# A change to a kernel

A Trainium2 kernel in Tile. Each change is traced through the code before it is run; then its result is given, and at the end why.

## The inputs

From the reference program:

~~~python
D_MODEL = 1024
BATCH = 1
SEQ = 256
DEPTH = 2
N_HEADS = 16
HEAD_DIM = D_MODEL // N_HEADS
N_KV_HEADS = 4
GROUP = N_HEADS // N_KV_HEADS
ROT_DIM = HEAD_DIM // 4
ROPE_THETA = 500000.0
WINDOW = 128
BLOCK = 128
CONV_WIDTH = D_MODEL
CONV_K = 3
D_FF = -(-8 * D_MODEL // (3 * 256)) * 256
Q_W = N_HEADS * HEAD_DIM
KV_W = N_KV_HEADS * HEAD_DIM
IN_COLS = Q_W + 2 * KV_W + 3 * CONV_WIDTH + 2 * D_MODEL
RMS_EPS = 1e-6
NEG_INF = -1e30
CHUNK = 64
N_A_LAYERS = DEPTH // 2
N_B_LAYERS = DEPTH - N_A_LAYERS
EPS = 1e-6
MA_HEADS = 8
MA_QK = 64
MA_V = D_MODEL // MA_HEADS
MA_CONV = 4
MA_QK_COLS = 2 * MA_HEADS * MA_QK
MA_PROJ = MA_QK_COLS + 2 * D_MODEL + 2 * MA_HEADS
SB_HEADS = 16
SB_DIM = D_MODEL // SB_HEADS
SB_BLOCK = 128
PEER_HEADS = 8
PEER_NKEYS = 128
PEER_EXPERTS = PEER_NKEYS * PEER_NKEYS
PEER_QDIM = 256
PEER_TOPK = 16
PEER_BLOCK = 128
_drawn_inputs = setup_inputs
def setup_inputs(seed=0):
    out = dict(first_inputs(seed))
    for name, value in second_inputs(seed + 1).items():
        if name != "x":
            out[name + "_2"] = value
    return out
def setup_inputs(seed=0):
    import zlib
    import numpy as np
    out = dict(_drawn_inputs(seed))
    spreads = {}
    factors = {'attn_sink': 8.0,
     'ada_b_2': 8.0,
     'norm_mix_g_2': 8.0,
     'norm_ffn_g_2': 8.0,
     'ma_hnorm_g_2': 8.0,
     'kv_ada_b_2': 8.0,
     'kv_norm_g_2': 8.0,
     'k_norm_g_2': 8.0,
     'sb_q_norm_g_2': 8.0}
    for name, (base, spread) in spreads.items():
        noise = np.random.default_rng([zlib.crc32(name.encode()), seed]).standard_normal(out[name].shape)
        drawn = base * np.exp(spread * noise) if base else spread * noise
        out[name] = __import__('jax').numpy.asarray(drawn.astype(out[name].dtype))
    for name, factor in factors.items():
        out[name] = (out[name] * factor).astype(out[name].dtype)
    return out
~~~

## The kernel

This version passes the check below. Parts that the changes do not touch are left out, as marked.

~~~python
from contextlib import ExitStack
import concourse.bass as bass
import concourse.tile as tile
from concourse import mybir
from concourse._compat import with_exitstack
F32 = mybir.dt.float32
BF16 = mybir.dt.bfloat16
F16 = mybir.dt.float16
F32R = mybir.dt.float32r
U32 = mybir.dt.uint32
AF = mybir.ActivationFunctionType
ALU = mybir.AluOpType
AX = mybir.AxisListType
D = 1024
S = 256
NT = 2
KD = D // 128
FF = 2816
KF = FF // 128
EPS = 1e-6
ROOT = 32.0
assert ROOT * ROOT == D
WSCALE = 32768.0
FIRST_HI, FIRST_LO = "aaaa", "vvvv"
FREE, LAST = 4, 6
TG = 32
NG = 128 // TG
AHOLD, HOLD, PACE = 24, 10, 85
NEG = -1e30
def bc(ap, shape):
    return ap.to_broadcast(shape)
class Norm:
    def __init__(self, net, gain, b=None, pool=None, twin=None):
        self.twin = twin
        self.net, self.gain, self.b = net, gain, b
        self.pool = pool or net.hp
        self.sp = net.np
    def prepare(self):
        net = self.net
        if self.b is None:
            self.a = net.np.tile([128, KD], F32, tag="gain", name="gain", bufs=2)
            net.nc.sync.dma_start(self.a, net.d[self.gain[0]][self.gain[1]])
        else:
            self.ab = self.sp.tile([128, D], F32, tag="ab", name="ab")
            net.nc.sync.dma_start(self.ab, self.gain)
        return self
    def begin(self):
        self.h = [self.pool.tile([128, KD, S], F32R, tag=n, name=n) for n in ("hhi", "hlo")]
        if self.b is not None:
            self.xa = [self.sp.tile([128, D], F32, tag=f"xa{t}", name="xa") for t in range(NT)]
        self.r = self.twin.r if self.twin else []
        self.ss = [self.net.sm.tile([128, 2], F32, tag="ss", name="ss") for t in range(NT)]
    def half(self, t, c):
        net, nc = self.net, self.net.nc
        if not hasattr(self, "h"):
            self.begin()
        s = slice(c * 512, (c + 1) * 512)
        if not self.twin:
            junk = net.np.tile([128, 512], BF16, tag="junk", name="junk")
            nc.scalar.activation(junk, net.x[t][:, s], AF.Square, accum_out=self.ss[t][:, c:c + 1])
        if not self.twin and c == 0:
            nc.vector.tensor_scalar(self.ss[t][:, 0:1], self.ss[t][:, 0:1], D * EPS, None, op0=ALU.add)
        if self.b is not None:
            nc.vector.tensor_tensor(self.xa[t][:, s], net.x[t][:, s], self.ab[:, s], op=ALU.mult)
    def finish(self, t, buf=None):
# ... lines 66 to 77 left out
        ps = [pool.tile([128, 4, 128], F32, tag=tag, name="tpx") for _ in range(2)]
# ... lines 79 to 91 left out
    def all(self):
        for t in range(NT):
            for c in range(2):
                self.half(t, c)
            self.finish(t, self.net.np.tile([128, D], F32, tag=("ab", "xa1")[t], name="xr") if self.b is None else None)
        return self.h
class Net:
    def __init__(self, ctx, tc, d):
        self.tc, self.nc, self.d = tc, tc.nc, d
        self.bg, self.calls, self.done, self.hold = [], 0, 0, 0
        self.gate, self.ahead = None, 0
        P = lambda name, bufs, **k: ctx.enter_context(tc.tile_pool(name=name, bufs=bufs, **k))
        self.const = P("const", 1)
        self.dram = P("dram", 1, space=bass.MemoryType.DRAM)
        self.np = P("np", 1)
        self.wraw = P("wraw", 4)
# ... lines 108 to 116 left out
        self.ident = self.const.tile([128, 128], F32, name="ident")
        self.x, self.early = [], []
        for t in range(NT):
            x = self.const.tile([128, D], F32, name=f"x{t}")
# ... lines 121 to 129 left out
        self.iota8 = self.const.tile([128, 16, 8], F16, name="iota8")
        self.iota4 = self.const.tile([128, 128, 4], F16, name="iota4")
        self.eps = self.const.tile([128, 1], F32, name="eps")
        nc.vector.memset(self.eps, EPS)
    def load_iota(self):
        nc, d = self.nc, self.d
        with self.tc.tile_pool(name="iota_f", bufs=1) as p:
            t = p.tile([128, 128], F32, name="iota_f")
            nc.sync.dma_start(t, d["c_iota"])
            nc.vector.tensor_copy(self.iota4, bc(t[:, :, None], [128, 128, 4]))
            nc.vector.tensor_copy(self.iota8, bc(t[:, 0:16, None], [128, 16, 8]))
    def scratch(self, ctx, name):
        self.scr = ctx.enter_context(self.tc.tile_pool(name=f"scr_{name}", bufs=2))
    def load(self, src):
        raw = self.wraw.tile([128, 1024], F32, tag="raw", name="raw")
        self.last_dma = self.nc.sync.dma_start(raw, src)
        return raw
    def split_w(self, src, lo_eng=None):
        nc = self.nc
        raw = self.early.pop(0) if self.early else self.load(src)
        hi = self.whi.tile([128, 1024], F32R, tag="hi", name="whi")
        lo = self.wlo.tile([128, 1024], F32R, tag="lo", name="wlo")
# ... lines 152 to 157 left out
        self.last_lo = lo_eng.tensor_tensor(lo, raw, hi.bitcast(F32), op=ALU.subtract)
        return hi, lo
    def mm3(self, out, lhs, rhs, start, stop):
        nc = self.nc
        nc.tensor.matmul(out, lhsT=lhs[0], rhs=rhs[0], start=start, stop=False)
        nc.tensor.matmul(out, lhsT=lhs[0], rhs=rhs[1], start=False, stop=False)
        return nc.tensor.matmul(out, lhsT=lhs[1], rhs=rhs[0], start=False, stop=stop)
    def mm3_pair(self, outs, lhss, rhss, start, stop):
        for i, (a, b) in enumerate(((0, 0), (0, 1), (1, 0))):
            for out, lhs, rhs in zip(outs, lhss, rhss):
                self.nc.tensor.matmul(out, lhsT=lhs[a], rhs=rhs[b], start=start and i == 0, stop=stop and i == 2)
    def pop(self):
        self.done += 1
        with self.tc.issue_after(self.last_dma.ins):
            self.bg.pop(0)()
    def tick(self):
        self.hold -= 1
        if self.hold >= 0:
            return
        self.calls += 1
        while self.bg and self.done * PACE < self.calls * 48:
            self.pop()
    def form_b(self, wsrc, act, nk=KD, bufs=None):
        w = self.split_w(wsrc)
        self.tick()
        out = self.ps.tile([128, S], F32, tag="mm", name="mmB")
        for k in range(nk):
            self.mm3(out, [v[:, k * 128:(k + 1) * 128] for v in w], [v[:, k, :] for v in act],
                     k == 0, k == nk - 1)
        return out
    def form_a(self, wsrcs, act, evac, n=512):
        ws = [self.split_w(s) for s in wsrcs]
        nk = 2 * len(ws)
        for t in range(NT):
            out = self.ps.tile([128, n], F32, tag="mm", name="mmA")
            for k in range(nk):
                w = ws[k // 2]
                c = (k % 2) * n
                self.mm3(out, [v[:, k, t * 128:(t + 1) * 128] for v in act], [v[:, c:c + n] for v in w],
                         k == 0, k == nk - 1)
            evac(t, out)
    def form_a_stream(self, wsrcs, act, evac, n=512):
        nk = 2 * len(wsrcs)
        outs = [self.ps.tile([128, n], F32, tag="mm", name="mmA") for _ in range(NT)]
        tail = len(wsrcs) - 4
        def mm(j, w, t):
            for kk in range(2):
                k = 2 * j + kk
                self.mm3(outs[t], [v[:, k, t * 128:(t + 1) * 128] for v in act],
                         [v[:, kk * n:kk * n + n] for v in w], k == 0, k == nk - 1)
# ... lines 208 to 218 left out
    def rstd(self, ss, n, scale):
        nc = self.nc
        r = self.sm.tile([128, n], F32, tag="rstd", name="rstd")
        nc.scalar.activation(r, ss, AF.Sqrt, bias=self.eps, scale=scale)
        nc.vector.reciprocal(r, r)
        return r
    def rstd2(self, ss):
        nc = self.nc
        r = self.sm.tile([128, 1], F32, tag="rstd1", name="rstd1", bufs=4)
        root = nc.scalar.activation(r, ss[:, 1:2], AF.Sqrt, bias=ss[:, 0:1])
        nc.vector.reciprocal(r, r)
        return r, root.ins
    def row(self, name, l, dst):
        src = self.d[name]
        n = dst.shape[-1]
        self.nc.sync.dma_start(dst, bass.AP(tensor=src.tensor, offset=src.offset + l * n, ap=[[0, 128], [1, n]]))
    def transpose_split(self, src, hi, lo, t, n=KD, scale=None):
        nc = self.nc
        for g in range(0, n, 4):
            p = self.pt.tile([128, 4, 128], F32, tag="tp", name="tps")
            m = min(4, n - g)
            for j in range(m):
                nc.tensor.transpose(p[:, j, :], src[:, (g + j) * 128:(g + j + 1) * 128], self.ident)
            oh, ol = hi[:, g:g + m, t * 128:(t + 1) * 128], lo[:, g:g + m, t * 128:(t + 1) * 128]
            nc.scalar.copy(oh, p[:, :m])
            nc.vector.tensor_tensor(ol, p[:, :m], oh.bitcast(F32), op=ALU.subtract)
    def post_norm_add(self, wsrcs, act, gname, nxt):
        nc, tc = self.nc, self.tc
        gb = self.scr.tile([128, D], F32, tag="gb", name="gb", bufs=1)
# ... lines 248 to 250 left out
        f = [self.scr.tile([128, D], F32, tag="f", name="f") for _ in range(NT)]
        ss = [self.sm.tile([128, 2], F32, tag="ss2", name="ss2") for _ in range(NT)]
        def evac(c):
            def go(t, out):
                s = slice(c * 512, (c + 1) * 512)
                junk = self.np.tile([128, 512], BF16, tag="junk", name="junk")
# ... lines 257 to 270 left out
            return go
        n = len(wsrcs) // 2
        for c in range(2):
            (self.form_a if n <= 4 else self.form_a_stream)(wsrcs[c * n:(c + 1) * n], act, evac(c))
        self.hold = HOLD
    def vec(self, name, l, n, pool, tag):
        t = pool.tile([128, n], F32, tag=tag, name=tag)
        self.nc.sync.dma_start(t, self.d[name][l])
        return t
    def first_layer(self, l, norm, nxt, setup=None):
        with ExitStack() as ctx:
            self._first_layer(ctx, l, norm, nxt, setup)
    def _first_layer(self, ctx, l, norm, nxt, setup):
        nc, tc, d = self.nc, self.tc, self.d
        self.scratch(ctx, f"f{l}")
        A = ctx.enter_context(tc.tile_pool(name=f"fa{l}", bufs=1))
        c2 = ctx.enter_context(ExitStack())
        A2 = c2.enter_context(tc.tile_pool(name=f"fmid{l}", bufs=1))
        B2 = c2.enter_context(tc.tile_pool(name=f"fmidb{l}", bufs=2))
        c1 = c2.enter_context(ExitStack())
        A1 = c1.enter_context(tc.tile_pool(name=f"fattn{l}", bufs=1))
        B = c1.enter_context(tc.tile_pool(name=f"fattnb{l}", bufs=2))
        h = norm.h
        qk = [A1.tile([128, 20, 64], F32, name=f"qk{t}") for t in range(NT)]
        vt = [[A1.tile([128, 4, 64], F32R, name=f"{n}{t}") for n in ("vthi", "vtlo")] for t in range(NT)]
        def ev_q(c):
            def go(t, out):
                nc.scalar.activation(qk[t][:, 8 * c:8 * c + 8, :], out, AF.Copy, scale=0.125)
            return go
        def ev_kv(t, out):
            nc.scalar.copy(qk[t][:, 16:20, :], out[:, 0:256])
            nc.scalar.copy(vt[t][0], out[:, 256:512])
            nc.vector.tensor_tensor(vt[t][1], out[:, 256:512], vt[t][0].bitcast(F32), op=ALU.subtract)
# ... lines 304 to 306 left out
        self.rope = A1.tile([128, NT, 2, 8], F32, name="rope")
        nc.sync.dma_start(self.rope, d["c_rope"])
        self.band = A1.tile([128, NT, S], F32, name="band")
        nc.sync.dma_start(self.band, d["c_band"])
        cw = self.vec("conv_w", l, 3 * KD, A, "cw")
        sink = A.tile([128, 16], F32, name="sink")
# ... lines 313 to 315 left out
        qT = [A1.tile([128, KD, S], F32R, name=n) for n in ("qThi", "qTlo")]
        kT = [A1.tile([128, 4, S], F32R, name=n) for n in ("kThi", "kTlo")]
        for t in range(NT):
# ... lines 319 to 321 left out
            r = [B.tile([128, 256], F32, tag="e", name=f"r{i}", bufs=6)[:, 0:160].rearrange("p (a b) -> p a b", b=8)
# ... lines 323 to 329 left out
            kd = B.tile([128, 4, 2, 64], F32, tag="pThi", name="kd", bufs=1)
            for i in range(2):
                nc.vector.tensor_copy(kd[:, :, i, :], qk[t][:, 16:20, :])
            for g in range(3):
                p = self.pt.tile([128, 4, 128], F32, tag="tp", name="tpq")
# ... lines 335 to 341 left out
        oT = [A2.tile([128, KD, S], F32R, name=n) for n in ("oThi", "oTlo")]
        def scores(t, g):
            mx = self.sm.tile([128, 4], F32, tag="mx", name="mx")
            nm = self.sm.tile([128, 4], F32, tag="nm", name="nm")
            sk = self.sm.tile([128, 4], F32, tag="sk", name="sk")
            dn = self.sm.tile([128, 4], F32, tag="dn", name="dn")
            scs = []
            sc2 = [self.pa.tile([128, 2, S], F32, tag="sc", name="sc") for j in range(2)]
# ... lines 350 to 354 left out
            for i in range(4):
                e = B.tile([128, S], F32, tag="e", name="e", bufs=6)
# ... lines 357 to 364 left out
        def values(t, g, nm, sk, dn, scs):
# ... lines 366 to 372 left out
            po = self.pa.tile([128, 2, 2, 128], F32, tag="sc", name="po")[0:64]
            for j in range(2):
                p = self.pt.tile([128, 2, 2, 128], F32, tag="tp", name="tpp")
# ... lines 376 to 378 left out
                pT = [B.tile([128, 2, 2, 128], F32R, tag=n, name=n, bufs=1) for n in ("pThi", "pTlo")]
# ... lines 380 to 389 left out
        pend = {}
        for i in range(len(todo) + 1):
            if i < len(todo):
                pend[i] = scores(*todo[i])
            if i:
                t, g = todo[i - 1]
                values(t, g, *pend.pop(i - 1))
        cv = [A2.tile([128, KD, S], F32R, name=n) for n in ("cvhi", "cvlo")]
        wb = d["w_gates"]
        def split(dst, c, src):
            nc.scalar.copy(dst[0][:, c, :], src)
            nc.vector.tensor_tensor(dst[1][:, c, :], src, dst[0][:, c, :].bitcast(F32), op=ALU.subtract)
        self.hold = AHOLD
        for c in range(KD):
            pcc = self.form_b(wb[l, 8 + c], h)
            cc = B2.tile([128, S], F32, tag="cc", name="cc")
            nc.scalar.copy(cc, pcc)
            pcx = self.form_b(wb[l, 16 + c], h)
            u = B2.tile([128, S + 2], F32, tag="u", name="u")
# ... lines 409 to 412 left out
            cn = B2.tile([128, S], F32, tag="cn", name="cn")
# ... lines 414 to 420 left out
        AM = c2.enter_context(tc.tile_pool(name=f"fmix{l}", bufs=1))
        mix = [AM.tile([128, KD, S], F32R, name=n) for n in ("mixhi", "mixlo")]
        for c in range(KD):
            y = []
            for i in range(2):
                pg = self.form_b(wb[l, 24 + 8 * i + c], h)
                th = B2.tile([128, S], F32, tag="th", name="th")
                nc.scalar.activation(th, pg, AF.Sigmoid)
                py = self.form_b(d[("w_ap", "w_cp")[i]][l, c], (oT, cv)[i])
                m = B2.tile([128, S], F32, tag=f"m{i}", name=f"m{i}")
# ... lines 431 to 437 left out
        F_ = ctx.enter_context(tc.tile_pool(name=f"ff{l}", bufs=1))
        BF = ctx.enter_context(tc.tile_pool(name=f"ffb{l}", bufs=2))
        h2 = ffn.h
        fT = [F_.tile([128, KF, S], F32R, name=n) for n in ("fhi", "flo")]
        sgs = [F_.tile([128, 512], F32, name=f"sg{t}") for t in range(NT)]
        def ev_gate(t, out):
            nc.scalar.activation(sgs[t], out, AF.Silu)
        def ev_up(t, out):
            nc.vector.tensor_tensor(sgs[t], sgs[t], out, op=ALU.mult)
            self.transpose_split(sgs[t], fT[0], fT[1], t, 4)
        for name, ev in (("w_gate_a", ev_gate), ("w_up_a", ev_up)):
            self.form_a([d[name][l, j] for j in range(4)], h2, ev)
        for c in range(4, KF):
            pg = self.form_b(d["w_gate"][l, c - 4], h2)
            sg = BF.tile([128, S], F32, tag="sg", name="sg")
# ... lines 453 to 457 left out
    def ada_setup(self, *tags):
        nc, d = self.nc, self.d
        cb = self.np.tile([128, D], F32, tag="xa0", name="cb")
        src = d["c"]
        nc.sync.dma_start(cb, bass.AP(tensor=src.tensor, offset=src.offset, ap=[[0, 128], [1, D]]))
        nc.scalar.activation(cb, cb, AF.Silu)
        self.csilu = cb
        self.ada_tags = tags
    def ada_vec(self, name, l, n):
        nc, d = self.nc, self.d
        col = self.const.tile([128, n], F32, name=f"ada_{name}{l}")
        bias = self.const.tile([128, n], F32, name=f"adab_{name}{l}")
        nc.sync.dma_start(bias, d[name + "_b"][l])
        def go(j):
            w = self.np.tile([128, D], F32, tag=self.ada_tags[j % len(self.ada_tags)], name="adaw")
            nc.sync.dma_start(w, d[name + "_w"][l, j])
            nc.vector.tensor_tensor_reduce(w, w, self.csilu, 1.0, 0.0, op0=ALU.mult, op1=ALU.add,
                                           accum_out=col[:, j:j + 1])
            if j % KD == KD - 1:
                s = slice(j - KD + 1, j + 1)
                nc.vector.tensor_tensor(col[:, s], col[:, s], bias[:, s], op=ALU.add)
        return col, [lambda j=j: go(j) for j in range(n)]
    def rows(self, name, items):
        nc = self.nc
        n = len(items) * KD
        cols = self.const.tile([128, n], F32, name=f"cols_{name}")
        for i, (g, scale) in enumerate(items):
# ... lines 485 to 489 left out
        p = self.pt.tile([128, 4, 128], F32, tag="tp", name="tprow")
        nc.tensor.transpose(p[0:n, 0, :], cols, self.ident)
        r = self.const.tile([n, 128], F32, name=f"rows_{name}")
        nc.scalar.copy(r, p[0:n, 0, :])
        dr = self.dram.tile([n, 128], F32, name=f"rowsd_{name}")
        nc.sync.dma_start(dr, r)
        return [bc(dr[i * KD:(i + 1) * KD, :].rearrange("a b -> (a b)")[None, :], [128, D]) for i in range(len(items))]
    def gated_x(self, t, c, out, gb, pool, nxt, tag="fg"):
        nc = self.nc
        s = slice(c * 512, (c + 1) * 512)
        f = pool.tile([128, 512], F32, tag=tag, name="fg")
        nc.vector.tensor_tensor(f, out, gb, op=ALU.mult)
        nc.vector.tensor_tensor(self.x[t][:, s], self.x[t][:, s], f, op=ALU.add)
        if nxt:
            nxt.half(t, c)
            if c == 1:
                nxt.finish(t)
    def gated_add(self, wsrcs, act, gb, nxt):
        nxt.prepare()
        for c in range(2):
            self.form_a(wsrcs[4 * c:4 * c + 4], act,
                        lambda t, out: self.gated_x(t, c, out, gb[:, c * 512:(c + 1) * 512], self.scr, nxt))
    def mlstm(self, norm, g1, nxt):
        nc, tc, d = self.nc, self.tc, self.d
        with ExitStack() as ctx:
            self.scratch(ctx, "ma")
            A = ctx.enter_context(tc.tile_pool(name="ma", bufs=1))
            B = ctx.enter_context(tc.tile_pool(name="mb", bufs=2))
            gb = A.tile([128, D], F32, name="g1b")
            nc.sync.dma_start(gb, g1)
            cw = A.tile([128, 4 * KD], F32, name="macw")
            nc.sync.dma_start(cw, d["ma_conv_w"])
            hg = A.tile([128, D], F32, name="mahg")
            self.row("ma_hnorm_g", 0, hg)
            bif = A.tile([128, 16], F32, name="mabif")
            self.row("ma_b_if", 0, bif)
            le = A.tile([128, 128], F32, name="le")
            gt = A.tile([128, 128], F32, name="gt")
            mkf = A.tile([128, 128], F32, name="mkf")
# ... lines 529 to 531 left out
            one = A.tile([128, 1], F32, name="one")
            nc.vector.memset(one, 1.0)
            h = norm.h
            va = [A.tile([128, 8, 129], F32, name=f"va{t}") for t in range(NT)]
            for t in range(NT):
                nc.vector.memset(va[t][:, :, 128:129], 1.0)
            def ev_v(c):
                def go(t, out):
                    nc.scalar.copy(va[t][:, 4 * c:4 * c + 4, 0:128], out)
                return go
            self.form_a([d["ma_w_vo"][j] for j in range(4)], h, ev_v(0))
            gates = [A.tile([128, 16], F32, name=f"gates{t}") for t in range(NT)]
            pgt = self.form_b(d["ma_w_if"], h)
            gT = A.tile([16, S], F32, name="gT")
            nc.scalar.copy(gT, pgt[0:16, :])
            pg = self.pa.tile([128, S], F32, tag="sc", name="pg")
# ... lines 548 to 553 left out
            for t in range(NT):
                f = gates[t][:, 8:16]
                e = self.sm.tile([128, 8], F32, tag="e8", name="e8")
# ... lines 557 to 559 left out
                q = A.tile([128, 8], F32, name=f"lf{t}")
                nc.vector.scalar_tensor_tensor(q, f, 0.0, e, op0=ALU.min, op1=ALU.subtract)
                lf.append(q)
            g3 = A.tile([128, 3, 8], F32, name="g3")
            pb = self.pa.tile([128, S], F32, tag="sc", name="pb")
# ... lines 565 to 568 left out
            bs = A.tile([128, 2, 8], F32, name="bs")
            beta = A.tile([8, 1], F32, name="beta")
# ... lines 571 to 575 left out
            p3 = self.pt.tile([128, 4, 128], F32, tag="tp", name="tp3")
            for j in range(3):
                nc.tensor.transpose(p3[0:8, j, :], g3[:, j, :], self.ident)
            s3 = A.tile([8, 3, 128], F32, name="s3")
            nc.vector.tensor_copy(s3, p3[0:8, 0:3, :])
            M = A.tile([8, 2, 128], F32, name="M")
            nc.vector.tensor_tensor_scan(M[:, 0, :], s3[:, 0, :], s3[:, 0, :], 0.0, op0=ALU.max, op1=ALU.max)
            in1 = A.tile([8, 1], F32, name="in1")
# ... lines 584 to 586 left out
            Md = self.dram.tile([8, 2, 128], F32, name="Md")
            nc.sync.dma_start(Md, M)
            Mb = A.tile([128, 8, 2, 128], F32, name="Mb")
            Mm = A.tile([128, 8, 2, 128], F32, name="Mm")
# ... lines 591 to 595 left out
            em = A.tile([128, 2, 8], F32, name="em")
            p4 = self.pt.tile([128, 4, 128], F32, tag="tp", name="tp4")
# ... lines 598 to 601 left out
            qk = [A.tile([128, S], F32, name=f"qkT{c}") for c in range(KD)]
            for c in (0, 4, 1, 5, 2, 6, 3, 7):
                p = self.form_b(d["ma_w_qk"][c], h)
                u = B.tile([128, S + 3], F32, tag="mu", name="mu")
                nc.vector.memset(u[:, 0:3], 0.0)
                nc.scalar.copy(u[:, 3:S + 3], p)
                cn = B.tile([128, S], F32, tag="mcn", name="mcn")
# ... lines 609 to 613 left out
            og = [A.tile([128, D], F32, name=f"og{t}") for t in range(NT)]
            def ev_o(c):
                def go(t, out):
                    s = slice(c * 512, (c + 1) * 512)
                    nc.scalar.activation(og[t][:, s], out, AF.Sigmoid)
                    n_ = num[t][:, 4 * c:4 * c + 4, 0:128]
                    ogv = og[t][:, s].rearrange("p (a b) -> p a b", a=4)
                    nc.vector.tensor_tensor(ogv, ogv, n_, op=ALU.mult)
                    yh, yl = [v[:, 4 * c:4 * c + 4, :] for v in y]
                    self.transpose_split(og[t][:, s], yh, yl, t, 4)
                return go
            self.form_a([d["ma_w_vo"][4 + j] for j in range(4)], h, ev_v(1))
            num = [A.tile([128, 8, 129], F32, name=f"num{t}") for t in range(NT)]
            ss = [A.tile([128, 8], F32, name=f"mss{t}") for t in range(NT)]
            def head(hh):
                r0, c = 64 * (hh % 2), hh // 2
                e = B.tile([128, 3, 128], F32, tag="me", name="me", bufs=4)
                for j, g, m in ((0, 0, Mm[:, hh, 0]), (1, 2, Mb[:, hh, 1]), (2, 1, Mm[:, hh, 1])):
                    nc.scalar.activation(e[:, j, :], m, AF.Exp, bias=g3[:, g, hh:hh + 1], scale=-1.0)
                psx = self.pa.tile([128, 3, 128], F32, tag="sc", name="mps")
# ... lines 634 to 638 left out
                po = self.pt.tile([128, 2, 129], F32, tag="tp", name="mpo")
# ... lines 640 to 642 left out
                for t in range(NT):
                    nc.vector.tensor_copy(num[t][:, hh, :], po[:, t, :])
                    jk = B.tile([128, 128], F32, tag="mjk", name="mjk")
# ... lines 646 to 648 left out
            y = [A.tile([128, KD, S], F32R, name=n) for n in ("myhi", "mylo")]
            for t in range(NT):
                r = self.sm.tile([128, 8], F32, tag="r8", name="r8")
                r2 = self.sm.tile([128, 8], F32, tag="r82", name="r82")
# ... lines 653 to 666 left out
    def shared_kv_sb(self, norm, norm_q, g1, nxt):
        nc, tc, d = self.nc, self.tc, self.d
        with ExitStack() as ctx:
            self.scratch(ctx, "sa")
            A = ctx.enter_context(tc.tile_pool(name="sa", bufs=1))
            B = ctx.enter_context(tc.tile_pool(name="sb", bufs=2))
            gb = A.tile([128, D], F32, name="sg1b")
            nc.sync.dma_start(gb, g1)
            ng = A.tile([128, 2, 64], F32, name="sbng")
            for i, n in enumerate(("sb_q_norm_g", "k_norm_g")):
                self.row(n, 0, ng[:, i, :])
            mk = A.tile([128, 3, 128], BF16, name="smk")
            idb = A.tile([128, 128], BF16, name="idb")
            mkf = A.tile([128, 3, 128], F32, name="smkf")
            tri = A.tile([128, 128], F32R, name="stri")
            neg = A.tile([128, 128], F32, name="sneg")
# ... lines 683 to 688 left out
            vz = [A.tile([128, 16, 2, 64], F32, name=f"svz{t}") for t in range(NT)]
            for t in range(NT):
                nc.gpsimd.memset(vz[t], 0.0)
            hT = [A.tile([128, KD, S], F32, name=n) for n in ("sqT", "skT")]
            def proj_tile(xs, t, which, c):
                x = xs[t][:, 8 * c:8 * c + 8, :]
                jk = B.tile([128, 8, 64], F32, tag="sjk", name="sjk", bufs=1)
                nc.scalar.activation(jk, x, AF.Square)
                ss = self.sm.tile([128, 8], F32, tag="s16", name="s16")
# ... lines 698 to 703 left out
                p = self.pt.tile([128, 4, 128], F32, tag="tp", name="tps")
# ... lines 705 to 707 left out
            xq = [A.tile([128, 16, 64], F32, name=f"sxq{t}") for t in range(NT)]
            xk = [A.tile([128, 16, 64], F32, name=f"sxk{t}") for t in range(NT)]
            def ev_qk(xs, which, c):
                def go(t, out):
                    nc.scalar.copy(xs[t][:, 8 * c:8 * c + 8, :], out)
                    proj_tile(xs, t, which, c)
                return go
            def ev_v(c):
                def go(t, out):
                    o = out.rearrange("p (a b d) -> p a b d", a=4, b=2)
                    for i in range(2):
                        nc.scalar.copy(vz[t][:, 8 * c + i:8 * c + 8:2, i, :], o[:, :, i, :])
                return go
# ... lines 721 to 727 left out
            oT = [A.tile([128, KD, S], F32R, name=n) for n in ("sohi", "solo")]
            tc.keep_in_program_order(nc.scalar.preload_act_table_set("natural_log_exp_and_others"))
            def logits(hh):
                r0, c = 64 * (hh % 2), hh // 2
                q, k = hT[0][r0:r0 + 64, c, :], hT[1][r0:r0 + 64, c, :]
                z = self.pt.tile([128, 3, 128], F32, tag="tp", name="sz")
# ... lines 734 to 736 left out
                e = B.tile([128, 3, 128], F32, tag="se", name="se", bufs=3)
# ... lines 738 to 741 left out
                eh = B.tile([128, 3, 128], F32R, tag="seh", name="seh", bufs=2)
                el = B.tile([128, 3, 128], F32R, tag="sel", name="sel", bufs=2)
# ... lines 744 to 746 left out
            def values(hh, z, e, eh, el, po):
                nc.tensor.matmul(z[:, 1, :], lhsT=neg, rhs=e[:, 2, :], start=False, stop=False, skip_group_check=True)
                nc.tensor.matmul(z, lhsT=tri, rhs=eh, start=False, stop=False, skip_group_check=True)
                nc.tensor.matmul(z, lhsT=tri, rhs=el, start=False, stop=True, skip_group_check=True)
                w = B.tile([128, 3, 128], F32, tag="sw", name="sw", bufs=3)
                last = nc.scalar.activation(w, z, AF.Exp)
                v = [vz[t][:, hh].rearrange("p a b -> p (a b)") for t in range(NT)]
                nc.tensor.matmul(po, lhsT=v[0], rhs=w[:, 0:2, :], start=(hh % 2 == 0), stop=False)
                nc.tensor.matmul(po[:, 128:256], lhsT=v[1], rhs=w[:, 2, :], start=False, stop=(hh % 2 == 1))
                return last
            nxt.prepare()
            acc, ws = [], {}
            def mix(t, j, cs=(0, 1)):
                if not acc:
                    acc.extend([self.ps.tile([128, 512], F32, tag="mm", name="acc") for _ in range(2)] for _ in range(NT))
                if t == 0 and j not in ws:
                    ws[j] = [self.split_w(d["sb_w_out"][4 * c + j]) for c in range(2)]
                for c in cs:
                    for k in range(2):
                        self.mm3(acc[t][c], [v[:, 2 * j + k, t * 128:(t + 1) * 128] for v in oT],
                                 [v[:, k * 512:(k + 1) * 512] for v in ws[j][c]], (j, k) == (0, 0), (j, k) == (3, 1))
# ... lines 768 to 771 left out
            for hh in range(16 + 2):
# ... lines 773 to 775 left out
                if g >= 0:
                    if g % 2 == 0:
                        po = self.pa.tile([128, S], F32, tag="sc", name="spo")
                    last = values(g, *pend.pop(g), po)
                    if g % 2:
                        self.split_act(oT, g // 2, po)
                for go in todo.pop(hh, []):
                    go()
            for hh in sorted(todo):
                for go in todo[hh]:
                    go()
            with tc.issue_after(last.ins):
                nc.scalar.preload_act_table_set("sqrt_and_others")
            for c in range(2):
# ... lines 790 to 795 left out
    def split_act(self, dst, c, src):
        nc = self.nc
        nc.scalar.copy(dst[0][:, c, :], src)
        nc.vector.tensor_tensor(dst[1][:, c, :], src, dst[0][:, c, :].bitcast(F32), op=ALU.subtract)
    def peer(self, l, norm, g2, nxt, shift, out=None):
        nc, tc, d = self.nc, self.tc, self.d
        N1, NA, FIN, GATE, TAIL = 64, 98, 58, 110, 4
        LAG = 128 - NA
        G0, G1 = 32, 90
        with ExitStack() as ctx:
            P = lambda c, name, bufs=1: c.enter_context(tc.tile_pool(name=f"{name}{l}", bufs=bufs))
            h = norm.h
            EA = P(ctx, "pea")
            slots = EA.tile([128, 4, S], F16, name="slots")
            gidx = EA.tile([128, TG], U32, name="gidx")
            dots = EA.tile([128, TG], F32, name="dots")
            gw = EA.tile([TG, 2, 128], F32, name="gw")
            gP = EA.tile([128, 3, TG], BF16, name="gP")
            wI, wP = slots[:, 0:2], slots[:, 2:4]
            AP1 = P(ctx, "pact")
            act1 = AP1.tile([128, N1, S], F32, name="act1")
# ... lines 817 to 819 left out
            def up(c, dst, lo_eng=None):
                w = self.split_w(d["peer_u"][l, c], lo_eng=lo_eng)
                p = self.pa.tile([128, S - TG], F32, tag="sc", name="pA")
                for k in range(KD):
                    mm = self.mm3(p, [v[:, k * 128:(k + 1) * 128] for v in w], [v[:, k, TG:S] for v in h],
                                  k == 0, k == KD - 1)
                return mm, nc.scalar.activation(dst[:, TG:S], p, AF.Gelu)
            def gather_setup():
                xg = self.np.tile([128, D], F32, tag="xa1", name="xg")
                nc.sync.dma_start(xg, shift)
                fg = self.wraw.tile([128, D], F32, tag="raw", name="fg")
                for g in range(NG):
                    nc.sync.dma_start(fg[g * TG:(g + 1) * TG, :], norm.xa[0][0:TG, :])
                nc.vector.tensor_tensor(xg, xg, fg, op=ALU.add)
                return xg
            def gather_places():
                e = gw[:, 0].rearrange("p (a b) -> p a b", a=8)
                nc.vector.scalar_tensor_tensor(e, pks[0][0:TG, 0], 128.0, pks[0][0:TG, 1], op0=ALU.mult, op1=ALU.add)
                eu = self.np.tile([128, 256], U32, tag="junk", name="eu")[0:TG, 0:128]
                nc.vector.tensor_scalar(eu, gw[:, 0], float(l * 16384), None, op0=ALU.add)
                for g in range(NG):
                    nc.sync.dma_start(gidx[g * TG:(g + 1) * TG, :], eu[:, g * TG:(g + 1) * TG])
            def gather(j):
                r = self.wraw.tile([128, D], F32, tag="raw", name="ug")
                nc.gpsimd.indirect_dma_start(out=r, out_offset=None, in_=d["peer_u_rows"],
                                             in_offset=bass.IndirectOffsetOnAxis(ap=gidx[:, j:j + 1], axis=0))
                return r
            def dot(j, r):
                nc.vector.tensor_tensor_reduce(r, r, xg, 1.0, 0.0, op0=ALU.mult, op1=ALU.add,
                                               accum_out=dots[:, j:j + 1])
            def gather_end():
                for g in range(NG):
                    nc.sync.dma_start(gw[:, 0, g * TG:(g + 1) * TG], dots[g * TG:(g + 1) * TG, :])
                nc.scalar.activation(gw[:, 0], gw[:, 0], AF.Gelu)
                nc.vector.tensor_tensor(gw[:, 0], gw[:, 0], gw[:, 1], op=ALU.mult)
                p = self.pt.tile([128, TG], F32, tag="tp", name="tpg")
                nc.tensor.transpose(p, gw[:, 0], self.ident[0:TG, 0:TG])
                r = dots
                nc.scalar.copy(r, p)
                for j in range(3):
                    nc.vector.tensor_copy(gP[:, j], r)
                    if j < 2:
                        nc.vector.tensor_tensor(r, r, gP[:, j], op=ALU.subtract)
            def spare(full=False):
                self.calls += 1
                if self.bg and (self.calls % 2 or full):
                    self.pop()
            steps, ends, pks = self.route(rctx, l, sc, wI, wP)
            took = 0
            got = {}
            turn = {}
            for j in range(TG):
                turn.setdefault(G0 + j * (G1 - G0) // TG, []).append(j)
            def gathers(c):
                if c == G0 - 4:
                    assert pks
                    gather_places()
                for j in turn.get(c, ()):
                    got[j] = gather(j)
                for j in turn.get(c - 2, ()):
                    dot(j, got.pop(j))
                if c == G1 + 2:
                    assert not got
                    gather_end()
            for c in range(64):
                mark = up(c, act1[:, c, :], nc.gpsimd if c % 3 == 0 else nc.vector)
                if c % 3:
                    with tc.issue_after(self.last_lo.ins):
                        while took < 1.7 * (c + 1):
                            took += next(steps, 1000)
                if c == 4:
                    xg = gather_setup()
                gathers(c)
                if c > FIN and self.bg:
                    if c == FIN + 1:
                        with tc.issue_after(self.last_dma.ins):
                            self.ada_setup("ab")
                    spare()
                if c == FIN:
                    with tc.issue_after(mark[0].ins), tc.issue_after(mark[1].ins):
                        for end in ends:
                            end()
                    nc.vector.tensor_copy(gw[:, 1].rearrange("p (a b) -> p a b", a=8), pks[0][0:TG, 2])
            assert next(steps, None) is None
            rctx.close()
            mid = ExitStack()
            B = P(mid, "peb", 2)
            act2 = P(mid, "pact2").tile([128, NA - N1, S], F32, name="act2")
            def row(c):
                c = c % NA
                return act1[:, c, :] if c < N1 else act2[:, c - N1, :]
            def weigh(hf, t0):
                pg = self.pt.tile([128, 64, 8], F32, tag="tp", name="pG")
                own = t0 < TG
                dt = BF16 if own else F16
                parts = [gP[:, j] for j in range(3)] if own else [wP[:, j] for j in range(2)]
                e2 = B.tile([128, 2, 128, 4], dt, tag="e2", name="e2")
                e0 = B.tile([128, 2, 64, 4], dt, tag="e0", name="e0")
                tg = lambda a, n: bc(a.rearrange("p (g t) -> p g t", t=4)[:, :, None, :], [128, 2, n, 4])
                i1, i2 = [wI[:, j, t0:t0 + 8] for j in range(2)]
                nc.vector.tensor_tensor(e2, bc(self.iota4[:, None], [128, 2, 128, 4]), tg(i2, 128), op=ALU.is_equal)
                nc.vector.tensor_tensor(e0, bc(self.iota4[:, None, hf * 64:hf * 64 + 64], [128, 2, 64, 4]), tg(i1, 64),
                                        op=ALU.is_equal)
                for g in range(2):
                    e1 = [B.tile([128, 2, 64, 4], dt, tag="e1", name="e1", bufs=2) for _ in parts[::2]]
                    u = slice(t0 + 4 * g, t0 + 4 * g + 4)
                    if own:
                        for j, p in enumerate(parts):
                            nc.vector.tensor_tensor(e1[j // 2][:, j % 2], e0[:, g], bc(p[:, None, u], [128, 64, 4]),
                                                    op=ALU.mult)
                    else:
                        nc.vector.tensor_tensor(e1[0], bc(e0[:, g:g + 1], [128, 2, 64, 4]),
                                                bc(wP[:, :, None, u], [128, 2, 64, 4]), op=ALU.mult)
                    for t in range(4):
                        for j in range(len(parts)):
                            nc.tensor.matmul(pg[:, :, 4 * g + t], lhsT=e2[:, g, :, t], rhs=e1[j // 2][:, j % 2, :, t],
                                             start=(j == 0), stop=(j == len(parts) - 1))
                rows = [(i, (hf * 64 + i) % NA) for i in range(64)]
                cuts = [0] + [i for i in range(1, 64) if rows[i][1] in (0, N1)] + [64]
                for i0, i1 in zip(cuts, cuts[1:]):
                    r0 = rows[i0][1]
                    tl, r0 = (act1, r0) if r0 < N1 else (act2, r0 - N1)
                    v = tl[:, r0:r0 + i1 - i0, t0:t0 + 8]
                    if own:
                        nc.scalar.activation(v, pg[:, i0:i1, :], AF.Copy, scale=1.0 / WSCALE)
                    else:
                        nc.vector.scalar_tensor_tensor(v, pg[:, i0:i1, :], 1.0 / WSCALE, v, op0=ALU.mult, op1=ALU.mult)
            acc = []
            def down(c):
                if not acc:
                    acc.extend([self.ps.tile([128, 512], F32, tag="mm", name="acc") for _ in range(2)] for _ in range(NT))
                if c < 128 - TAIL // 2:
                    gh, gl = wr[:, 0, c % 2, :], wr[:, 1, c % 2, :]
                else:
                    w2 = C.tile([128, 2, S], F32R, tag="wr2", name="wr2")
# ... lines 955 to 958 left out
                def mm(t, j):
                    ts_ = slice(t * 128, (t + 1) * 128)
                    self.mm3(acc[t][j], (gh[:, ts_], gl[:, ts_]), [y[:, j * 512:(j + 1) * 512] for y in v],
                             c == 0, c == 127)
                if c >= 128 - TAIL:
                    return mm
                for t in range(NT):
                    for j in range(2):
                        mm(t, j)
            done = 0
            for c in range(64, NA):
                up(c, row(c), nc.vector)
                gathers(c)
                while done < 32 and done * (NA - 65) < (c - 63) * 32:
                    weigh(0, (8 * done + TG) % S)
                    done += 1
            wr = self.np.tile([128, 2, 2, S], F32R, tag="xa1", name="wr")
            for c in range(LAG):
                down(c)
                up(NA + c, row(NA + c), nc.vector)
                spare(True)
            done = 0
            for c in range(LAG, 64):
                down(c)
                while done < 32 and done * (63 - LAG) < (c - LAG + 1) * 32:
                    weigh(1, 8 * done)
                    done += 1
            for c in range(64, 128 - TAIL):
                down(c)
                spare(2 * len(self.bg) > GATE - c)
                if c == NA - 1:
                    mid.close()
                    C = P(ctx, "pec", 2)
                if c == GATE:
# ... lines 993 to 995 left out
                    gb = [C.tile([128, 512], F32, tag="g2b", name="g2b") for _ in range(2)]
# ... lines 997 to 1007 left out
    def top16(self, todo):
        nc = self.nc
        for s, v, idx, s2 in todo:
            nc.vector.max(v[:, 0:8], s)
        for s, v, idx, s2 in todo:
            nc.vector.max_index(idx[:, 0:8], v[:, 0:8], s)
        for s, v, idx, s2 in todo:
            nc.vector.match_replace(s2, v[:, 0:8], s, -3.0e38)
        for s, v, idx, s2 in todo:
            nc.vector.max(v[:, 8:16], s2)
        for s, v, idx, s2 in todo:
            nc.vector.max_index(idx[:, 8:16], v[:, 8:16], s2)
    def scores(self, ctx, l, h):
        nc, tc, d = self.nc, self.tc, self.d
        A = ctx.enter_context(tc.tile_pool(name=f"ra{l}", bufs=1))
        sc = [A.tile([128, 16, 128], F32, name=f"sc{t}") for t in range(NT)]
        with ExitStack() as c1:
            B = c1.enter_context(tc.tile_pool(name=f"rq{l}", bufs=1))
            sk = B.tile([128, 256], F32, name="sk")
            nc.sync.dma_start(sk, d["peer_sk"][l])
            q4 = B.tile([128, 4, S], F32, name="q4")
            def ev_q(t, out):
                q = B.tile([128, 512], F32, tag="qt", name="qt", bufs=2)
                nc.scalar.copy(q, out)
                p = self.pt.tile([128, 4, 128], F32, tag="tp", name="tpq")
                for j in range(4):
                    nc.tensor.transpose(p[:, j, :], q[:, j * 128:(j + 1) * 128], self.ident)
                nc.scalar.copy(q4[:, :, t * 128:(t + 1) * 128], p)
            self.form_a([d["peer_wq_a"][l, j] for j in range(4)], h, ev_q)
            for g in range(4):
                qs = [q4[:, j, :] for j in range(4)] if g == 0 else []
                for c in range(4 * g - 4, 4 * g) if g else ():
                    p = self.form_b(d["peer_wq"][l, c], h)
                    q = B.tile([128, S], F32, tag="q", name="q", bufs=6)
                    nc.scalar.copy(q, p)
                    qs.append(q)
                for t in range(NT):
                    ps = self.pa.tile([128, 4, 128], F32, tag="sc", name="pss")
# ... lines 1046 to 1050 left out
    def route(self, ctx, l, sc, wI, wP):
        nc, tc, d = self.nc, self.tc, self.d
        B = ctx.enter_context(tc.tile_pool(name=f"rb{l}", bufs=1))
        def start(t):
            v = B.tile([128, 8, 2, 16], F32, tag="v", name="v")
            iu = B.tile([128, 8, 2, 16], U32, tag="iu", name="iu")
            for c in range(8):
                self.top16([(sc[t][:, 2 * c + i, :], v[:, c, i, :], iu[:, c, i, :],
                             B.tile([128, 128], F32, tag=f"sa{i}", name="sa")) for i in range(2)])
                yield 2.0
            fi = B.tile([128, 2, 16, 8], F16, tag="fi", name="fi")
            nc.vector.tensor_copy(fi.rearrange("p i k h -> p h i k"), iu)
            gv = B.tile([128, 8, 16], F32, tag="gv", name="gv")
            pu = B.tile([128, 8, 16], U32, tag="pu", name="pu")
            for hh in range(0, 8, 2):
                todo = []
                for i in range(2):
                    cand = B.tile([128, 16, 16], F32, tag=f"ca{i}", name="cand")
                    nc.vector.tensor_tensor(cand, bc(v[:, hh + i, 0, :, None], [128, 16, 16]),
                                            bc(v[:, hh + i, 1, None, :], [128, 16, 16]), op=ALU.add)
                    todo.append((cand.rearrange("p a b -> p (a b)"), gv[:, hh + i, :], pu[:, hh + i, :],
                                 B.tile([128, 256], F32, tag=f"sb{i}", name="sb")))
                self.top16(todo)
                yield 4.0
            ab = B.tile([128, 2, 8, 16], U32, tag="ab", name="ab")
            nc.vector.tensor_scalar(ab[:, 0], pu, 4, None, op0=ALU.logical_shift_right)
            nc.vector.tensor_scalar(ab[:, 1], pu, 15, None, op0=ALU.bitwise_and)
            af = B.tile([128, 2, 16, 8], F16, tag="af", name="af")
            nc.vector.tensor_copy(af.rearrange("p i s h -> p i h s"), ab)
            pk = B.tile([128, 3, 8, 16], F32, tag="pk", name="pk", bufs=2)
            for i in range(2):
                oh = B.tile([128, 16, 16, 8], F16, tag="oh", name="oh")
# ... lines 1083 to 1093 left out
        def end(t, pk):
            w = pk[:, 2]
            nc.scalar.activation(w, w, AF.Exp)
            sm = self.sm.tile([128, 8], F32, tag="r8", name="gsum")
# ... lines 1098 to 1101 left out
            p = self.pt.tile([128, 4, 128], F32, tag="tp", name="tpr")
# ... lines 1103 to 1106 left out
            r = B.tile([128, 128], F32, tag="wr", name="wr")
# ... lines 1108 to 1114 left out
def layout(inp):
# ... lines 1116 to 1118 left out
    def tile_b(w):
        L, K, N = w.shape
        return np.ascontiguousarray(w.reshape(L, K // 128, 128, N // 128, 128).transpose(0, 3, 2, 1, 4)
                                    .reshape(L, N // 128, 128, K))
    def tile_a(w):
        L, K, N = w.shape
        return np.ascontiguousarray(w.reshape(L, K // 256, 2, 128, N // 512, 512).transpose(0, 4, 1, 3, 2, 5)
                                    .reshape(L, (N // 512) * (K // 256), 128, 1024))
    def fm(v):
        return np.ascontiguousarray(np.moveaxis(v.reshape(v.shape[:-1] + (v.shape[-1] // 128, 128)), -1, -2))
    cat["c_ident"] = np.eye(128, dtype=np.float32)
    cat["x"] = f("x").reshape(S, D)
    if "w_in" in inp:
# ... lines 1132 to 1147 left out
        L = cw.shape[0]
# ... lines 1149 to 1189 left out
    if "peer_u_2" in inp:
# ... lines 1191 to 1194 left out
        L = sk.shape[0]
# ... lines 1196 to 1203 left out
def body(ctx, tc, d, out):
# ... lines 1205 to 1223 left out
        def __init__(self, i, col, o):
            super().__init__(net, None, b=col[:, o:o + KD])
            self.i = i
        def prepare(self):
            self.gain = row(self.i)
            return super().prepare()
    made = []
    def row(i):
        if i >= len(made):
            if i < 5:
                assert not net.bg, len(net.bg)
                a = ada[0]
                items = [(gm[0], a[:, 8:16]), (None, a[:, 16:24]), (gf[0], a[:, 32:40]), (None, a[:, 40:48]),
                         (None, a[:, 24:32])]
            else:
                a = ada[1]
                items = [(net.gk, kv[:, 8:16]), (gm[1], a[:, 8:16]), (None, a[:, 16:24]), (gf[1], a[:, 32:40]),
                         (None, a[:, 40:48]), (None, a[:, 24:32])]
            made.extend(net.rows(f"{i}", items))
        return made[i]
    net.first_layer(0, norms[0], norms[1], setup)
    kv = ada.pop(1)
    norms += [Late(0, ada[0], 0), Late(2, ada[0], 24), Late(5, kv, 0), Late(8, ada[1], 24)]
    net.first_layer(1, norms[1], norms[2])
# ... lines 1248 to 1250 left out
    net.peer(0, norms[3], lambda: row(3), norms[4], row(4))
    assert not net.bg
    net.shared_kv_sb(norms[4], (row(6), ada[1][:, 0:KD]), row(7), norms[5])
    net.peer(1, norms[5], lambda: row(9), None, row(10), out)
def kernel(**inputs):
# ... lines 1256 to 1261 left out
    for name, a in cat.items():
        arrays[f"in_{name}"] = a
        aps[name] = nc.dram_tensor(f"in_{name}", a.shape, mybir.dt.from_np(a.dtype), kind="ExternalInput").ap()
    out = nc.dram_tensor("out_0_dram", (S, D), F32, kind="ExternalOutput").ap()
    with tile.TileContext(nc) as tc:
        body(tc, aps, out)
    r = run_bass_kernel_spmd(nc, [arrays], core_ids=[0])
    return np.asarray(r.results[0]["out_0_dram"]).reshape(1, S, D)
~~~

## The check

Each version is built for the chip and then run in the instruction-level simulator with its race detector on. The run must end, and the outputs must be finite and agree with the reference within bounds. A version can fail by a data race, a semaphore race, a deadlock, NaN or inf, wrong values, a read of memory that it has not written, or a refusal by the build. The simulator fills memory that was never written with NaN and refuses most reads of bytes that still belong to an earlier tile. Tile gives a tile its slot at its first write; tiles of one tag take their slots in the order in which the code first writes them, while other ready work may be reordered; a deadlock over slots is found when the kernel is built.

## Change 1, to the kernel above

~~~diff
--- before.py
+++ after.py
@@ -801,7 +801,7 @@
         nc, tc, d = self.nc, self.tc, self.d
         N1, NA, FIN, GATE, TAIL = 64, 98, 58, 110, 4
         LAG = 128 - NA
-        G0, G1 = 32, 90
+        G0, G1 = 32, 91
         with ExitStack() as ctx:
             P = lambda c, name, bufs=1: c.enter_context(tc.tile_pool(name=f"{name}{l}", bufs=bufs))
             h = norm.h
@@ -824,10 +824,13 @@
                     mm = self.mm3(p, [v[:, k * 128:(k + 1) * 128] for v in w], [v[:, k, TG:S] for v in h],
                                   k == 0, k == KD - 1)
                 return mm, nc.scalar.activation(dst[:, TG:S], p, AF.Gelu)
+            xd = [self.dram.tile([128, D], F32, name=f"xd{t}{l}") for t in range(NT)]
             def gather_setup():
                 xg = self.np.tile([128, D], F32, tag="xa1", name="xg")
                 nc.sync.dma_start(xg, shift)
-                fg = self.wraw.tile([128, D], F32, tag="raw", name="fg")
+                for t in range(NT):
+                    nc.sync.dma_start(xd[t], self.x[t])
+                fg = self.x[0]
                 for g in range(NG):
                     nc.sync.dma_start(fg[g * TG:(g + 1) * TG, :], norm.xa[0][0:TG, :])
                 nc.vector.tensor_tensor(xg, xg, fg, op=ALU.add)
@@ -840,7 +843,7 @@
                 for g in range(NG):
                     nc.sync.dma_start(gidx[g * TG:(g + 1) * TG, :], eu[:, g * TG:(g + 1) * TG])
             def gather(j):
-                r = self.wraw.tile([128, D], F32, tag="raw", name="ug")
+                r = self.x[j % 2]
                 nc.gpsimd.indirect_dma_start(out=r, out_offset=None, in_=d["peer_u_rows"],
                                              in_offset=bass.IndirectOffsetOnAxis(ap=gidx[:, j:j + 1], axis=0))
                 return r
@@ -874,11 +877,13 @@
                 if c == G0 - 4:
                     assert pks
                     gather_places()
+                for j in turn.get(c - 3, ()):
+                    with tc.issue_after(self.last_lo.ins):
+                        dot(j, got.pop(j))
                 for j in turn.get(c, ()):
+                    assert len(got) < 2
                     got[j] = gather(j)
-                for j in turn.get(c - 2, ()):
-                    dot(j, got.pop(j))
-                if c == G1 + 2:
+                if c == G1 + 3:
                     assert not got
                     gather_end()
             for c in range(64):
@@ -989,6 +994,8 @@
                 if c == NA - 1:
                     mid.close()
                     C = P(ctx, "pec", 2)
+                    for t in range(NT):
+                        nc.sync.dma_start(self.x[t], xd[t])
                 if c == GATE:
                     tc.keep_in_program_order(nc.scalar.preload_act_table_set("sqrt_and_others"))
                     if nxt:
~~~

### Trace

1. The hunks, in diff order.
- `G0, G1 = 32, 91`: changes the `turn` schedule and both trip numbers derived from `G1`.
- `xd`: two DRAM tiles [128, 1024] F32 in `self.dram`, named `xd{t}{l}`.
- `gather_setup`: copies `self.x[0]` and `self.x[1]` to `xd`; `fg` becomes `self.x[0]` instead of a `wraw` slot of tag `raw`.
- `gather(j)`: its destination becomes `self.x[j % 2]` instead of a `raw` slot.
- `gathers(c)`: the dots come first and move from `c - 2` to `c - 3`, placed inside `tc.issue_after(self.last_lo.ins)`; an assert on `len(got)` is added; `gather_end` moves from `G1 + 2` to `G1 + 3`.
- Third loop, `c == NA - 1`: DMAs from `xd[t]` back into `self.x[t]`.

2. The schedule `G0 + j * (G1 - G0) // TG` is now 32 + j*59//32.
- j=0: 32. j=1: 33. j=2: 118//32=3, so 35. j=3: 37. j=4: 39. j=5: 41. j=6: 43. j=7: 413//32=12, so 44. j=8: 46.
- Middle: j=16: 944//32=29, so 61. j=17: 1003//32=31, so 63. j=18: 1062//32=33, so 65.
- End: j=29: 1711//32=53, so 85. j=30: 1770//32=55, so 87. j=31: 1829//32=57, so 89.
The spacing is 1.84, so no trip holds two gathers.

3. Can a gather overwrite `self.x[j % 2]` before the dot of j-2 has been traced? The dot of j-2 comes at c_{j-2}+3. The distance c_j - c_{j-2} is a floor difference of 118/32 = 3.69, hence at least 3. At c=35, `dot(0, ...)` is traced first, then `assert len(got) < 2` sees {1}, then gather 2 writes `x[0]`. At c=44, dot 5 precedes gather 7, with {6} held. At c=46, dot 6 precedes gather 8. At c=63, gather 17 finds {16}, since dot 15 (c_15 = 32+27 = 59) was traced at 62. The assert holds throughout. Program order gives dot then gather on the same tile, so the WAR edge and its semaphore come from the dependency tracking.

4. Do the saved bytes stay correct? `nc.sync.dma_start(xd[t], self.x[t])` is traced at c=4, before `fg` receives `norm.xa[0][0:TG, :]`. The Trainium skill, on DMA queues, states that two DMAs through one engine are unordered and only the full completion count orders them; here the write to `x[0]` overlaps a tracked read of `x[0]`, so a wait is generated. The four `fg` DMAs cover partitions 0-31, 32-63, 64-95 and 96-127, all 128, before the `tensor_tensor` reads them. `self.rows` already uses a DRAM tile of this pool in the same write-then-read manner.

5. Are the names of `xd` distinct in a pool with `bufs` 1? They are `xd00`, `xd10`, then `xd01`, `xd11` for the second call. Each has its own name. No SBUF is added, and two `raw` users leave.

6. Is `self.x` read between c=4 and the restore? The background items are the `go(j)` of `ada_vec`, which touch `adaw`, `csilu`, `col` and `bias`. `up` reads `h`, and `down` as printed reads `wr` and weights. The restore at c=97 of the third loop is traced after the last dot and ahead of `GATE` = 110, where `gb` is set up. The body of the final add is left out; the printed `gated_x` is the user of `x`. The restored tiles are whole, [128, 1024] each.

7. Operand legality: `dot` writes `r` in place on VectorE with `xg` as the other input, both F32 in SBUF starting at partition 0. The indirect DMA from GpSimd into a const tile has the same shape as before. `issue_after(self.last_lo.ins)`: `last_lo` may be a GpSimd instruction when c % 3 == 0, and it was issued by an earlier `up` or the current one. It is always earlier in program order than the dot, so the edge goes forward and by itself cannot close a cycle. For c=64..97, `up(c, row(c), nc.vector)` precedes `gathers(c)` likewise.

8. Now the move of `gather_end`. It is the printed writer of `gP`: `nc.vector.tensor_copy(gP[:, j], r)`. It now runs at `c == G1 + 3`, which is 94. The last dot is at 89+3 = 92, so `assert not got` passes at 94. In which trip is `gP` first read?

9. The reader is `weigh` with `own = t0 < TG`: `parts = [gP[:, j] for j in range(3)]`. The second loop calls `weigh(0, (8 * done + TG) % S)` while `done * (NA - 65) < (c - 63) * 32`, that is done*33 < (c-63)*32.
- c=64: bound 32, so done 0 runs (0 < 32), then 33 < 32 is false. t0 = 32, not own.
- c=80: bound 544; done 16 gives 528 < 544 and runs. t0 = 160, not own.
- c=91: bound 896; done 27 gives 891 < 896 and runs, t0 = 248. done 28 gives 924, stops.
- c=92: bound 928; done 28 gives 924 < 928 and runs. t0 = (224+32) % 256 = 0, so own.
- c=93: bound 960; done 29 gives 957 < 960 and runs, t0 = 8, own.
- c=94: `gathers(94)` calls `gather_end`, then done 30 (990 < 992) runs.
So the first `gP` reads are traced at c=92 and 93, two trips before the writes.

10. Check against the previous constants: `G1 + 2` with `G1` = 90 is 92, and `gathers(c)` stands before the `while` in the trip. The old code wrote `gP` in exactly the trip that first reads it, with no slack. The new value 94 breaks that.

11. Could another line have filled `gP`? It is allocated afresh in `EA` per call as `gP = EA.tile([128, 3, TG], BF16, name="gP")`. No printed line but `gather_end` writes it; three lines after `act1` are left out. Dependency tracking follows program order, so a read traced before the write never waits for it; the later write instead waits for the read. At c=92, `tensor_tensor(e1[...], e0[:, g], bc(p[:, None, u], ...), op=ALU.mult)` reads `gP[:, j, 0:4]` with nothing written in it. Those bytes are unwritten or an earlier tile's.

12. Weighing: the rotation of `self.x`, the save and restore, and the `got` assert hold. The read of `gP` at trips 92 and 93 is certain on every schedule and happens in the first `peer` call. NaN reaching an output or wrong values would only be downstream of it. The forecast is a read of memory never written, met first in `weigh(0, 0)`.

Verdict before the run: it reads memory that it has not written, or goes out of bounds (chance of passing: 3 in 100).

### Result

The version read memory that it had not written, or went out of bounds.

~~~text
RuntimeError: Attempt to read data for sbuf tensor gP_11707 (id: 1662) accessed memory that's potentially conflicting with
  - fg_11660 (line 500, id: 1655)
~~~

## Trying a fix

Step 9 found it: `weigh` reads `gP` in trips 92 and 93, before `gather_end` at 94. `gP_11707` (id 1662) still holds bytes of `fg_11660` (id 1655), the tile of `gated_x` at line 500. `gather_end` must precede trip 92's `weigh`; 92 is also the last dot's trip.

~~~diff
--- before.py
+++ after.py
@@ -884,5 +884,5 @@
                     assert len(got) < 2
                     got[j] = gather(j)
-                if c == G1 + 3:
+                if c == G1 + 1:
                     assert not got
                     gather_end()
~~~

With `G1 + 1` = 92, trip 92 first traces dot 31, which empties `got`, then `gather_end` writes `gP`, and only then comes `weigh(0, 0)`. The assert holds, and each reader of `gP` waits for its write. No space is added. What remains is risk that the first fault hid: the gathers into `self.x` and the restore from `xd` at trip 97 of the last loop, with the final add partly left out. These look tracked, so a pass is likely. Chance of passing: 84 in 100.

The patched version passed the check.

The pass confirms that the write of `gP` at trip 92 precedes its readers, and that the rotation of `self.x` passes with its save and restore; the patched version was not run on a chip. It cures the fault and keeps the whole change but the later trip. It gives up slack: dot 31 and `gather_end` now share trip 92, where two trips lay between the last dot and `gather_end` before the change. No printed line ties `G1 + 1` to the first own `weigh`, so another `G1` needs the count again.

## Why change 1 failed

The rule that decides is program order: a read traced before the write never waits for it, and the write waits for the read instead. The traced order comes from the code, and the slot check from the message.

Before the change, `G1 + 2` with `G1` = 90 gave 92, and `gathers(c)` stands before the `while`. That alone protected the first own `weigh`.

A chip would be harmed too (not run): `weigh` would multiply stale bytes into the weights of tokens 0 to 15.

The trace in hindsight. Steps 8 and 9 decided it: writer at 94, first own read at 92. Step 10 rightly found the old constants without slack, and the patched version stands at that same trip.

Three counts are false. Step 9 puts the reads at 92 and 93 both "two trips before the writes"; that fits 92, while 93 is one trip before. Step 1 speaks of "both trip numbers derived from `G1`"; the printed code derives only one from it, the trip of `gather_end`. Steps 1 and 6 place the restore in the "Third loop" / "the third loop"; `range(64, 128 - TAIL)` is the fifth loop over `c`, after `range(64)`, `range(64, NA)`, `range(LAG)` and `range(LAG, 64)`. Trip 97 is right, and nothing in the finding depends on these counts. Step 7 also speaks of an edge where `last_lo` is a GpSimd instruction; `issue_after` adds edges only from instructions on that instruction's own engine, so the VectorE dot gets none there. That no cycle closes still holds.

The result settles step 11's doubt about the left-out lines after `act1`: they did not fill `gP`. It also settles its "unwritten or an earlier tile's" as the latter. That the failing call is the first `peer`, as step 12 says, is not shown by the message. Step 6 rested partly on left-out lines; the pass of the patched version bears out its save and restore.

To carry over. When a loop constant moves the trip at which a tile is produced, work out the first trip that consumes it from the pacing inequality of the consumer, wrap-around of the index included, and compare the two in traced order.
